# A change to a kernel

A Trainium2 kernel in Tile. Each change is traced through the code before it is run; then its result is given, and at the end why.

## The inputs

From the reference program:

~~~python
D_MODEL = 1024
BATCH = 1
SEQ = 2048
DEPTH = 1
N_META = 16
MIX_WIDTH = D_MODEL
POOL_WIDTH = MIX_WIDTH // 2
POOL_WINDOWS = (2, 4, 8, 16)
N_POOL_GROUPS = 4
POOL_GROUP = POOL_WIDTH // N_POOL_GROUPS
GLA_HEADS = 4
GLA_VDIM = MIX_WIDTH - POOL_WIDTH
GLA_HEAD_V = GLA_VDIM // GLA_HEADS
GLA_KDIM = GLA_VDIM // 2
GLA_HEAD_K = GLA_KDIM // GLA_HEADS
GATE_RANK = 16
GATE_NORMALIZER = 16.0
CHUNK = 64
N_GROUPS = 4
EXPERTS_PER_GROUP = 4
N_EXPERTS = N_GROUPS * EXPERTS_PER_GROUP
TOP_K_IN_GROUP = 2
EXPERT_HIDDEN = D_MODEL // 4
EPS = 1e-6
IN_COLS = POOL_WIDTH + 2 * GLA_KDIM + 2 * GLA_VDIM + GATE_RANK
SPLIT_POINTS = (POOL_WIDTH,
                POOL_WIDTH + GLA_KDIM,
                POOL_WIDTH + 2 * GLA_KDIM,
                POOL_WIDTH + 2 * GLA_KDIM + GLA_VDIM,
                POOL_WIDTH + 2 * GLA_KDIM + 2 * GLA_VDIM)
kernel_name = "hymba_pool_gla_hmoe_block"
_drawn_inputs = setup_inputs
def setup_inputs(seed: int = 0) -> dict:
    key = jax.random.key(seed)
    ks = jax.random.split(key, 20)
    n = jax.random.normal
    D = D_MODEL
    return {
        "x": n(ks[0], (BATCH, SEQ, D), jnp.float32),
        "meta_tokens": n(ks[1], (N_META, D), jnp.float32),
        "norm_mix_w": 1.0 + 0.05 * n(ks[2], (DEPTH, D), jnp.float32),
        "w_in": n(ks[3], (DEPTH, D, IN_COLS), jnp.float32) * D ** -0.5,
        "w_gate_up": n(ks[4], (DEPTH, GATE_RANK, GLA_KDIM), jnp.float32) * GATE_RANK ** -0.5,
        "b_gate": 0.1 * n(ks[5], (DEPTH, GLA_KDIM), jnp.float32),
        "gla_norm_w": 1.0 + 0.05 * n(ks[6], (DEPTH, GLA_HEAD_V), jnp.float32),
        "pool_w": n(ks[7], (DEPTH, N_POOL_GROUPS, POOL_GROUP, POOL_GROUP), jnp.float32) * POOL_GROUP ** -0.5,
        "pool_scale": 1.0 + 0.05 * n(ks[8], (DEPTH, POOL_WIDTH), jnp.float32),
        "w_out": n(ks[9], (DEPTH, MIX_WIDTH, D), jnp.float32) * MIX_WIDTH ** -0.5,
        "norm_ffn_w": 1.0 + 0.05 * n(ks[10], (DEPTH, D), jnp.float32),
        "w_router_group": n(ks[11], (DEPTH, D, N_GROUPS), jnp.float32) * D ** -0.5,
        "b_router_group": 0.01 * n(ks[12], (DEPTH, N_GROUPS), jnp.float32),
        "w_router_expert": n(ks[13], (DEPTH, D, N_EXPERTS), jnp.float32) * D ** -0.5,
        "b_router_expert": 0.01 * n(ks[14], (DEPTH, N_EXPERTS), jnp.float32),
        "w_expert_gate": n(ks[15], (DEPTH, N_EXPERTS, D, EXPERT_HIDDEN), jnp.float32) * D ** -0.5,
        "w_expert_up": n(ks[16], (DEPTH, N_EXPERTS, D, EXPERT_HIDDEN), jnp.float32) * D ** -0.5,
        "w_expert_down": n(ks[17], (DEPTH, N_EXPERTS, EXPERT_HIDDEN, D), jnp.float32) * EXPERT_HIDDEN ** -0.5,
        "final_norm_w": 1.0 + 0.05 * n(ks[18], (D,), jnp.float32),
    }
def setup_inputs(seed=0):
    import zlib
    import numpy as np
    out = dict(_drawn_inputs(seed))
    spreads = {}
    factors = {'b_router_group': 4.605, 'b_router_expert': 8.0}
    for name, (base, spread) in spreads.items():
        noise = np.random.default_rng([zlib.crc32(name.encode()), seed]).standard_normal(out[name].shape)
        drawn = base * np.exp(spread * noise) if base else spread * noise
        out[name] = __import__('jax').numpy.asarray(drawn.astype(out[name].dtype))
    for name, factor in factors.items():
        out[name] = (out[name] * factor).astype(out[name].dtype)
    return out
~~~

## The kernel

This version passes the check below. Parts that the changes do not touch are left out, as marked.

~~~python
import numpy as np
from contextlib import ExitStack
import concourse.bass as bass
import concourse.bacc as _bacc
import concourse.tile as _tile
from concourse import mybir
F32 = mybir.dt.float32
F32R = mybir.dt.float32r
BF = mybir.dt.bfloat16
I32 = mybir.dt.int32
AF = mybir.ActivationFunctionType
OP = mybir.AluOpType
AX = mybir.AxisListType
PSUM = bass.MemoryType.PSUM
DRAM = bass.MemoryType.DRAM
NT = 16
D = 1024
KB = 8
NMETA = 16
NE = 16
EPS = 1e-6
SCALE = 2.0 ** 26
CAP = 320
MEDIUM = 288
SMALL = 256
MID = 5
LARGE = 10
EARLY = 13
FIRST = 2
OOB = 4096.0
GB, RB = 6, 6
WRB = 5
def newton_rstd(nc, pool, name, ms, n, p=128, out=None):
    y = pool.tile([128, n], F32, name=f"{name}_y")[:p]
    t = pool.tile([128, n], F32, name=f"{name}_t")[:p]
    r = pool.tile([128, n], F32, name=f"{name}_r")[:p] if out is None else out
    nc.scalar.activation(y, ms, AF.Ln)
    nc.scalar.activation(y, y, AF.Exp, scale=-0.5)
    if n == 1:
        nc.vector.scalar_tensor_tensor(t, y, y, ms, op0=OP.mult, op1=OP.mult)
# ... lines 41 to 46 left out
def seed_rstd(nc, pool, ms, n, p=128):
    V = nc.vector
    y = pool.tile([128, n], F32, name="sr_y", bufs=3)[:p]
    t = pool.tile([128, n], F32, name="sr_t", bufs=3)[:p]
# ... lines 51 to 61 left out
def body(ctx, tc, I, O):
    nc = tc.nc
    V = nc.vector
    out = O["out"]
    per = ctx.enter_context(tc.tile_pool(name="per", bufs=1))
    dram = ctx.enter_context(tc.tile_pool(name="dram", bufs=1, space=DRAM))
    psum = ctx.enter_context(tc.tile_pool(name="psum", bufs=1, space=PSUM))
    raw = ctx.enter_context(tc.tile_pool(name="raw", bufs=3))
    c1 = ctx.enter_context(ExitStack())
    st = c1.enter_context(tc.tile_pool(name="st", bufs=1))
    we = c1.enter_context(tc.tile_pool(name="we", bufs=2))
    sl = c1.enter_context(tc.tile_pool(name="sl", bufs=1))
    wk = c1.enter_context(tc.tile_pool(name="wk", bufs=2))
    def bank(tag, shape=(128, 512)):
        return psum.tile(list(shape), F32, name=tag, bufs=2 if tag == "mm" else 1)
    def must_follow(ins, earlier):
        for o_ in earlier:
            tc.add_manual_dep(ins.ins, o_.ins.name,
                              mybir.DependencyInfo(mybir.DependencyClass.Sync, mybir.DependencyReason.DATA),
                              reason="rows written through indices")
    def queued_after(ins, earlier):
        tc.add_manual_dep(ins.ins, earlier.ins.name,
                          mybir.DependencyInfo(mybir.DependencyClass.NoSync, mybir.DependencyReason.DATA),
                          reason="order in the queue")
    def load_raw(src):
        r = raw.tile([128, 1024], F32, name="raw")
        nc.sync.dma_start(r, src)
        return r
    def split_scaled(hi, lo, src, s):
        return (nc.scalar.activation(hi, src, AF.Copy, scale=s),
                V.scalar_tensor_tensor(lo, src, s, hi.bitcast(F32), op0=OP.mult, op1=OP.subtract))
    def split(hi, lo, src, eng=None):
        return (nc.scalar.activation(hi, src, AF.Copy),
                (eng or V).tensor_tensor(lo, src, hi.bitcast(F32), op=OP.subtract))
    WP = [[per.tile([128, 1024], F32R, name=f"ws{k}{h}") for h in range(2)] for k in range(KB // 2)]
    WS = [[WP[k // 2][h][:, (k % 2) * 512:(k % 2) * 512 + 512] for h in range(2)] for k in range(KB)]
    WB = [[per.tile([128, 1060], F32R, name=f"wb{k}{h}") for h in range(2)] for k in range(KB)]
    nc.scalar.preload_act_table_set("natural_log_exp_and_others")
    X, R = {}, {}
    def load_x(t):
        xt = we.tile([128, KB, 128], F32, name="xt", bufs=1)
        nc.sync.dma_start(xt, I["xT"][t - 1])
        return xt
    def split_x(t, xt):
        c = slice(16 + 128 * ((t + 1) % 2), 144 + 128 * ((t + 1) % 2))
        X[t] = XH[:, :, c], XL[:, :, c]
        split(*X[t], xt)
    XM = st.tile([128, KB, 48], F32R, name="XM")
    XH = st.tile([128, KB, 272], F32R, name="XH")
    XL = st.tile([128, KB, 272], F32R, name="XL")
    vecs = per.tile([128, 3, KB], F32, name="vecs")
    nc.scalar.dma_start(vecs, I["vecs"])
    nm, nf, gn = vecs[:, 0, :], vecs[:, 1, :], vecs[:, 2, 0:1]
    ident = per.tile([128, 128], F32, name="ident")
# ... lines 116 to 118 left out
    caus_f = st.tile([128, 128], F32, name="caus_f")
# ... lines 120 to 123 left out
    def iota(name, n, step, base=0, pm=0, pool=per):
        a = pool.tile([128, n], F32, name=name)
        nc.gpsimd.iota(a, pattern=[[step, n]], base=base, channel_multiplier=pm, allow_small_or_imprecise_dtypes=True)
        return a
    iota16 = iota("iota16", 16, 1)
    FIXED = 2
    def by_expert(name, fixed, rest):
        a = sl.tile([128, 16], F32, name=name)
        nc.gpsimd.memset(a[:, :FIXED], fixed)
        nc.gpsimd.memset(a[:, FIXED:], rest)
        return a
# ... lines 135 to 141 left out
    counts = sl.tile([128, 16], F32, name="counts")
    place = per.tile([128, 16], F32, name="place")
    expert_at = per.tile([128, 16], I32, name="expert_at")
    desc4 = iota("desc4", 4, -1, base=4, pool=sl)
    tok_all = iota("tok_all", NT, 128, pm=1)
    ones_b = per.tile([128, 128], BF, name="ones_b")
    V.memset(ones_b, 1.0)
    before_b = per.tile([128, 128], BF, name="before_b")
    V.tensor_tensor(before_b, caus_f, ident, op=OP.subtract)
    sv_all = per.tile([128, NT, 8], F32, name="sv_all")
    nc.gpsimd.memset(sv_all, 0.0)
    tab = per.tile([128, 48, 8], I32, name="tab")
# ... lines 154 to 159 left out
    table = dram.tile([48 * 128, 8], I32, name="table")
    table_fill = nc.gpsimd.dma_start(table.rearrange("(p n) w -> p n w", n=48), tab)
    hn_dram = dram.tile([NT * 128, D], F32, name="hn_dram")
    oe = dram.tile([NT * 128, D], F32, name="oe")
    tab2 = dram.tile([128, 8], I32, name="tab2")
    y_dram = dram.tile([NT, 128, 512], F32, name="y_dram")
    reset = st.tile([128, 4, 64], F32, name="reset")
    V.memset(reset, 1.0)
    V.memset(reset[:, :, 0:1], 0.0)
    rstd_all = st.tile([128, NT + 1], F32, name="rstd_all")
    nrstd_all = st.tile([128, NT + 1], F32, name="nrstd_all")
    rl_all = sl.tile([128, NT, 20], F32, name="rl_all")
    r0 = st.tile([128, KB, 20], F32, name="r0")
    wgu = st.tile([17, 256], F32, name="wgu")
    bias_r = sl.tile([128, 20], F32, name="bias_r")
    wr = st.tile([128, KB, 20], F32, name="wr")
    wr2 = st.tile([128, KB, 52], F32R, name="wr2")
    pw = st.tile([128, 4, 128], F32, name="pw")
    scratch = [st.tile([128, 1536], F32, name="scr0"), st.tile([128, 1280], F32, name="scr1")]
# ... lines 179 to 182 left out
    UT = [a[:, 0:1088].rearrange("p (g t) -> p g t", g=4) for a in scratch]
    sc = st.tile([128, 4, 128], F32, name="sc")
    GA = [st.tile([17, 128], F32, name=f"ga{i}") for i in range(2)]
    S = [st.tile([128, 2, 128], F32, name=f"S{i}") for i in range(2)]
    acc = [sl.tile([128, 16], BF, name=f"acc{i}") for i in range(2)]
    rec = [sl.tile([128, 2, 8], I32, name=f"rec{i}") for i in range(3)]
# ... lines 189 to 196 left out
    def late_constants():
        nc.gpsimd.dma_start(wgu, I["wgu"])
        nc.gpsimd.dma_start(bias_r, I["rbias"].partition_broadcast(128))
        nc.gpsimd.dma_start(wr, I["wr"])
        nc.gpsimd.dma_start(pw, I["pw"])
        V.tensor_tensor(wr, wr, vecs[:, 1, :, None].to_broadcast([128, KB, 20]), op=OP.mult)
        V.tensor_tensor(pw, pw, vecs[:, 2, 1:5, None].to_broadcast([128, 4, 128]), op=OP.mult)
        V.tensor_copy(wr2[:, :, 20:32], iota16[:, None, 0:1].to_broadcast([128, KB, 12]))
        queued_after(split(wr2[:, :, 0:20], wr2[:, :, 32:52], wr)[0], marks[2])
    oe_ops, table_ops, out_ops = [], [], []
    marks = {}
    def load_rstd(t, load_after=(), square_after=None):
        n = 128 if t else NMETA
        xn = wk.tile([128, D], F32, name="xn")
        must_follow(nc.sync.dma_start(xn[:n], I["xn"][t - 1] if t else I["mn"]), load_after)
        sq = wk.tile([128, D], BF, name="sq", bufs=1)
        ss = wk.tile([128, 1], F32, name="ss")
        s_ = nc.scalar.activation(sq[:n], xn[:n], AF.Square, accum_out=ss[:n])
        if square_after:
            queued_after(s_, square_after)
        ms = wk.tile([128, 1], F32, name="ms")
        V.tensor_scalar(ms[:n], ss[:n], 1.0 / D, EPS, op0=OP.mult, op1=OP.add)
        r = newton_rstd(nc, wk, "rs", ms[:n], 1, n, rstd_all[:n, t:t + 1])
        V.tensor_scalar(nrstd_all[:n, t:t + 1], r, -1.0, None, op0=OP.mult)
    GROUPS = ((0, 0, 512), (1, 0, 512), (1, 512, 786), (1, 786, 1060))
    GROUPS_META = ((0, 0, 256), (1, 0, 264), (1, 264, 528))
    def proj_evac(t, i, p, after=None):
        def meta(dst, src):
            o_ = nc.scalar.activation(dst[:m], src[:m], AF.Copy, scale=rs)
            if after:
                must_follow(o_, after)
            V.scalar_tensor_tensor(dst[:m], src[32:48], rs, dst[:m], op0=OP.mult, op1=OP.add)
        m = 128 if t else NMETA
        rs = rstd_all[:m, t:t + 1]
        if i == 0:
            if t:
                kq = we.tile([128, 512], F32, name="kq")
                marks[t] = nc.scalar.activation(kq, p, AF.Copy, scale=rs)
                v = we.tile([128, 512], F32, name="v")
            else:
                kq = we.tile([128, 512], F32, name="kq0", tag="o2", bufs=1)
                meta(kq[:, :256], p[:, :256])
                v = wk.tile([128, 512], F32, name="v0", tag="y")
            g = we.tile([128, 16], F32, name="g") if t else kq[:, 256:272]
            G = e = None
            if t:
                G = wk.tile([128, 512], F32, name="G")
                e = we.tile([128, 512], F32, name="e", bufs=1)
# ... lines 245 to 254 left out
        if i == 1:
            nc.scalar.activation(v, p, AF.Copy, scale=rs)
            return
        a, b, o0 = (0, 258, 16) if i == 2 else (258, 512, 0)
        if i == 2:
            nc.scalar.activation(g, p[:, :16], AF.Copy, scale=rs)
        else:
            V.tensor_copy(rl_all[:, t - 1, :], p[:, 254:274])
        pr = p[:, o0:o0 + b - a]
        nc.scalar.activation(e[:, a:b], pr, AF.Exp, scale=nrstd_all[:, t:t + 1])
        V.tensor_scalar(e[:, a:b], e[:, a:b], 2.0 ** 60, 1.0, op0=OP.min, op1=OP.add)
        nc.scalar.activation(e[:, a:b], e[:, a:b], AF.Ln)
        nc.scalar.activation(e[:, a:b], e[:, a:b], AF.Exp, scale=-1.0)
        V.scalar_tensor_tensor(G[:, a:b], pr, rs, e[:, a:b], op0=OP.mult, op1=OP.mult)
    def proj_k(t, k, g, p):
# ... lines 270 to 281 left out
    def proj(t):
        for i, g in enumerate(GROUPS):
            p = bank(("mm", "mm", "m2", "mm")[i])
            for k in range(KB):
                proj_k(t, k, g, p)
            proj_evac(t, i, p)
# ... lines 288 to 292 left out
        after = None
# ... lines 294 to 305 left out
    def gla(t):
# ... lines 307 to 321 left out
        def wt(i):
            return scratch[0][:, i * 256:i * 256 + 256].rearrange("p (f t) -> p f t", f=2)[:, :, :n]
        la = wt(0)
        nc.scalar.activation(la, z, AF.Abs)
        nc.scalar.activation(la, la, AF.Exp, scale=-1.0)
        nc.scalar.activation(la, la, AF.Ln, bias=1.0)
        l2 = wt(1)
# ... lines 329 to 336 left out
        E1, E2, ke = wt(3), wt(4), wt(5)
        nc.scalar.activation(E1, b_, AF.Exp, scale=1.0 / 16.0)
        nc.scalar.activation(E2, b_, AF.Exp, scale=-1.0 / 16.0)
        if meta:
            V.tensor_mul(ke, tp[:, 0:2, :n], E2)
# ... lines 342 to 358 left out
        keT = we.tile([128, 2, 128], F32, name="keT", bufs=1)
        nc.scalar.activation(keT[:n], tk[:n], AF.Copy)
        if not meta:
            sp = bank("sp", (128, 4, 128))
            for f in range(2):
# ... lines 364 to 373 left out
        if t < NT:
# ... lines 375 to 377 left out
            if not meta:
                d2 = we.tile([128, 2], F32, name="d2")
# ... lines 380 to 390 left out
        o2 = we.tile([128, 4, 128], F32, name="o2", bufs=1)
        nc.scalar.activation(o2, o, AF.Square)
        so = we.tile([128, 4], F32, name="so")
        V.tensor_reduce(so, o2, axis=AX.X, op=OP.add)
        mo = we.tile([128, 4], F32, name="mo")
        V.tensor_scalar(mo, so, 1.0 / 128, EPS, op0=OP.mult, op1=OP.add)
        ro = newton_rstd(nc, we, "ro", mo, 4)
        y = wk.tile([128, 4, 128], F32, name="y")
# ... lines 399 to 402 left out
    def r0_part(jb):
        ps = bank("m2", (128, 256))
        for c in range(4):
            if c % 2 == 0:
                r = load_raw(I["woT"][jb, c // 2])
            h = wk.tile([128, 512], F32R, name="yh")
            l = wk.tile([128, 512], F32R, name="yL")
            queued_after(split(h, l, r[:, c % 2 * 512:c % 2 * 512 + 512])[0], marks[jb + 4])
            for d in range(2):
                k, cs = 2 * c + d, slice(d * 256, d * 256 + 256)
# ... lines 413 to 415 left out
        rt = we.tile([128, 256], F32, name="r0t", bufs=1)
# ... lines 417 to 423 left out
    def pool_weights():
        for k in range(KB):
            if k % 2 == 0:
                r = load_raw(I["wpool"][k // 2])
            split_scaled(WS[k][0], WS[k][1], r[:, k % 2 * 512:k % 2 * 512 + 512], nm[:, k:k + 1])
# ... lines 429 to 441 left out
    def load_pair(p):
        for t in (2 * p + 1, 2 * p + 2):
            split_x(t, load_x(t))
        rows = bank("tp")
        for t, c, n in ((0, 0, NMETA), (2 * p + 1, 16, 128), (2 * p + 2, 144, 128)):
            if t or not p:
                nc.tensor.transpose(rows[:, c:c + n], rstd_all[:n, t:t + 1].to_broadcast([n, 128]), ident[:n, :n])
        rb = we.tile([128, 272], F32, name="rb", bufs=1)
        c = 16 if p else 0
        nc.scalar.activation(rb[:, c:], rows[:, c:272], AF.Copy)
        X["rb"] = rb
    def load_rows(t):
        xn = wk.tile([128, D], F32, name="xn")
        nc.sync.dma_start(xn, I["xn"][t - 1])
        yl = we.tile([128, 512], F32, name="v")
        nc.sync.dma_start(yl, y_dram[t - 1])
        X[t] = xn, yl
# ... lines 459 to 475 left out
    def mix_y(t):
        yl = X[t][1]
        ty = bank("zg", (128, 4, 128))
        for b in range(4):
            nc.tensor.transpose(ty[:, b, :], yl[:, b * 128:(b + 1) * 128], ident)
        yh = wk.tile([128, 4, 128], F32R, name="yh")
        yL = wk.tile([128, 4, 128], F32R, name="yL")
        split(yh, yL, ty)
        X[t] = X[t] + (yh, yL)
    def pool_mix(t):
        if len(X[t]) == 2:
            mix_y(t)
        o = 128 * ((t + 1) % 2)
        ut = UT[(t - 1) // 2 % 2][:, :, o:o + 144]
        s2 = we.tile([128, 4, 144], F32, name="s2", tag="kq")
        V.tensor_add(s2[:, :, 2:144], ut[:, :, 2:144], ut[:, :, 1:143])
        s4 = we.tile([128, 3, 144], F32, name="s4", tag="e", bufs=1)
        V.tensor_add(s4[:, :, 4:144], s2[:, 1:4, 4:144], s2[:, 1:4, 2:142])
        s8 = we.tile([128, 2, 144], F32, name="s8", tag="keT", bufs=1)
        V.tensor_add(s8[:, :, 8:144], s4[:, 1:3, 8:144], s4[:, 1:3, 4:140])
        s16 = we.tile([128, 128], F32, name="s16", bufs=1)
        V.tensor_add(s16, s8[:, 1, 16:144], s8[:, 1, 8:136])
        pd = we.tile([128, 4, 128], F32, name="pd", tag="o2", bufs=1)
        for gi, sw in enumerate((s2[:, 0, 16:144], s4[:, 0, 16:144], s8[:, 0, 16:144], s16)):
            V.scalar_tensor_tensor(pd[:, gi, :], sw, 0.5 ** (gi + 1), ut[:, gi, 16:144], op0=OP.mult, op1=OP.subtract)
        ph = wk.tile([128, 4, 128], F32R, name="ph", tag="G")
        pl = wk.tile([128, 4, 128], F32R, name="pl", tag="y")
# ... lines 503 to 505 left out
    def out_proj(t, a):
        xn, _, yh, yL, ph, pl = X[t]
        if a == 0:
            OUT[t] = (wk.tile([128, 20], F32, name="lg"), wk.tile([128, 3], F32, name="s3"),
                      wk.tile([128, D], BF, name="sq", bufs=1))
# ... lines 511 to 524 left out
    def route_pick(t):
        T = lambda n, w, dt=F32: wk.tile([128, w], dt, name=n)
# ... lines 527 to 535 left out
        def first(out_, src, m):
            V.scalar_tensor_tensor(sc4, src, m, desc4, op0=OP.is_equal, op1=OP.mult)
            V.tensor_reduce(m4, sc4, axis=AX.X, op=OP.max)
            V.tensor_scalar(out_, sc4, m4, None, op0=OP.is_equal)
        V.tensor_reduce(gm, lg[:, 0:4], axis=AX.X, op=OP.max)
        first(ohg, lg[:, 0:4], gm)
        et = wk.tile([128, 4, 4], F32, name="et")
# ... lines 543 to 550 left out
        E = wk.tile([128, 2, 4, 4], F32, name="E")
# ... lines 552 to 555 left out
        A = T("A", 16, BF)
        V.tensor_tensor(A, Ef[:, 0], Ef[:, 1], op=OP.add)
        nc.scalar.activation(xn, xn, AF.Copy, scale=r)
        nc.scalar.dma_start(hn_dram[(t - 1) * 128:t * 128, :], xn)
        OUT[t] = lg, r, gm, m1, m2, Ef, A, xn
    def route_rest(t):
        T = lambda n, w, dt=F32: wk.tile([128, w], dt, name=n)
# ... lines 563 to 611 left out
        ix = T("ix", 2, I32)
        last = V.tensor_copy(ix, vv)
        V.scalar_tensor_tensor(den, p2, 1.0, sg, op0=OP.add, op1=OP.mult)
        V.reciprocal(w[:, 0:1], den)
# ... lines 616 to 625 left out
        for j in range(2):
# ... lines 627 to 631 left out
            table_ops.append(s_)
        oe_ops.append((-1, nc.gpsimd.dma_start(oe[i * 128:t * 128, :], xn)))
        if t == EARLY + 1:
            V.tensor_copy(acc[(i + 1) % 2], A)
        elif t < NT:
            V.tensor_tensor(acc[(i + 1) % 2], acc[i % 2], A, op=OP.add)
        V.tensor_copy(sv[:, 2:4], w)
# ... lines 639 to 648 left out
        V.tensor_copy(sv[:, 6:7], r)
        return last
    def rank_experts():
        n = NE - FIXED
        key = wk.tile([128, 16], F32, name="v16")
        V.scalar_tensor_tensor(key, counts, 16.0, iota16, op0=OP.mult, op1=OP.subtract)
        sq = wk.tile([128, 512], F32, name="sq", bufs=1)
# ... lines 656 to 664 left out
        at = wk.tile([128, 16], F32, name="t1")
        V.tensor_reduce(at[:, FIXED:], g, axis=AX.X, op=OP.add)
        V.tensor_copy(expert_at[:, FIXED:], at[:, FIXED:])
    DW = [[WB[4 + f][h][:, :1024] for h in range(2)] for f in range(2)]
# ... lines 669 to 676 left out
    def expert(e):
        if e < FIXED:
            return slice(e, e + 1)
        if e not in at_place:
            at_place[e] = nc.values_load(expert_at[0:1, e:e + 1], engines=(mybir.EngineType.SP,), min_val=0, max_val=NE - 1,
                                         skip_runtime_bounds_check_because="a permutation of the experts")
        return bass.ds(at_place[e], 1)
    def gate_slot(e, k):
        return WS[k] if e % 2 == 0 else [WB[k // 2][h][:, (k % 2) * 512:(k % 2) * 512 + 512] for h in range(2)]
    def load_chunks(n, pool=None):
        ops = []
        while len(chunks) < min(n, len(stream)):
            kind, e, i = stream[len(chunks)]
            if pool and len(chunks) % WRB % 2:
                r = pool.tile([128, 1024], F32, name="wr", bufs=WRB - 3)
            else:
                r = raw.tile([128, 1024], F32, name="raw")
            ops.append(nc.sync.dma_start(r, I["wgu_e" if kind == "g" else "wd_e"][expert(e), i][0]))
            chunks.append(r)
        return ops
    done = [0]
    def split_chunk(eng=None):
        r = chunks[done[0]]
        kind, e, i = stream[done[0]]
        done[0] += 1
        if kind == "d":
            hi, lo = DW[i]
        else:
            hi, lo = WP[i] if e % 2 == 0 else (WB[i][h][:, :1024] for h in range(2))
        return split(hi, lo, r, eng)
# ... lines 707 to 726 left out
    def rest_weights(ks):
        for k in ks:
            r = load_raw(I["wrest"][k])
            for c0, c1_, src, s in ((0, 512, r[:, :512], nm),
                                    (512, 528, wgr[:, k, :16], nm),
                                    (528, 1040, r[:, 512:1024], nm),
                                    (1040, 1060, wgr[:, k, 16:], nf)):
                ops = split_scaled(WB[k][0][:, c0:c1_], WB[k][1][:, c0:c1_], src, s[:, k:k + 1])
        return ops[:1]
# ... lines 736 to 739 left out
    for t in range(1, NT + 1):
        if 2 <= t < NT:
            split_x(t + 1, load_x(t + 1))
        if t > 2:
            proj(t)
        elif t == 1:
            gla(0)
        if 2 <= t < NT:
# ... lines 748 to 758 left out
    def before_block(b):
        out_weights((b,))
        if b == 3:
            mix_y(1)
# ... lines 763 to 765 left out
    for t in range(1, NT + 1):
        if t < NT:
            load_rows(t + 1)
        if t % 2 and t < NT - 1:
            pool_pair((t + 1) // 2)
            if t < NT - 3:
# ... lines 772 to 781 left out
        out_proj(t, 1)
        early = t % 2 and t < NT - 1
        if t > 1 and early:
            route_rest(t - 1)
        out_proj(t, 2)
        if not early:
            route_rest(t - 1)
        route_pick(t)
# ... lines 790 to 792 left out
    rank = per.tile([128, NT], F32, name="rank")
    fbase = per.tile([128, 1], F32, name="fbase")
    nbi = per.tile([128, 1], I32, name="nbi")
    def left_by(mk, j):
        sq = mk.tile([128, D // 2], F32, name="sq")
        who = sq[:, 256:512].rearrange("p (t e) -> p t e", t=NT)
        full, lev = sq[:, 112:112 + NT], sv_all[:, :, 4 + 3 * j]
        V.tensor_tensor(who, sv_all[:, :, j:j + 1].to_broadcast([128, NT, NE]), iota16[:, None, :].to_broadcast([128, NT, NE]),
                        op=OP.is_equal)
        V.tensor_tensor(who, who, place[:, None, :].to_broadcast([128, NT, NE]), op=OP.mult)
        V.tensor_reduce(full, who, axis=AX.X, op=OP.add)
        for at in (LARGE, MID):
            V.scalar_tensor_tensor(lev, full, float(at), lev, op0=OP.is_ge, op1=OP.add)
        V.tensor_scalar(lev, lev, 3.0, None, op0=OP.is_ge)
    def count_left(mk):
        sq = mk.tile([128, D // 2], F32, name="sq")
# ... lines 809 to 826 left out
    with ExitStack() as c2:
        me = c2.enter_context(tc.tile_pool(name="me", bufs=1, reuse_waits="tile"))
        mk = c2.enter_context(tc.tile_pool(name="mk", bufs=1, reuse_waits="tile"))
        xh0 = me.tile([128, KB, CAP], F32R, name="xh0")
        xl0 = me.tile([128, KB, CAP], F32R, name="xl0")
        xh1 = me.tile([128, 2, CAP], F32R, name="xh1")
        xl1 = me.tile([128, 2, CAP], F32R, name="xl1")
        XE = [[(xh0[:, k, :], xl0[:, k, :]) for k in range(KB)],
              [tuple(WB[6 + k // 3][h][:, (k % 3) * CAP:(k % 3 + 1) * CAP] for h in range(2)) for k in range(6)]
              + [(xh1[:, k, :], xl1[:, k, :]) for k in range(2)]]
        HB = me.tile([128, 2, 2 * CAP], F32R, name="HB")
        tab_e = me.tile([128, 2, 2, 8], I32, name="tab_e")
        hidden_done, evicted, low, scaled, high = [None], [None], [None], [None], [None]
        part = (0, 2, 1)
        JS = [(0, 1, 2) if e < LARGE else (0, 1) for e in range(NE)]
        FROM = [0 if e < MID else 32 if e < LARGE else 64 for e in range(NE)]
        ROWS = [(128, 128, 64 - c0) for c0 in FROM]
        COLS = [(64, 192, c0) for c0 in FROM]
        XG, RT = {0: {}, 1: {}}, {}
        def ind(out_, in_, idx, scatter, add=False):
            off = bass.IndirectOffsetOnAxis(ap=idx, axis=0)
            kw = {"compute_op": OP.add} if add else {}
            return nc.gpsimd.indirect_dma_start(
                out=out_, out_offset=off if scatter else None, in_=in_, in_offset=None if scatter else off,
                bounds_check=(out_ if scatter else in_).shape[0] - 1, oob_is_err=False, **kw)
        def col(e, j, w, f=False):
            return (tabf if f else tab)[:ROWS[e][j], NE * part[j] + e, w:w + 1]
        short = [me.tile([128, D], F32, name=f"xs{i}") for i in range(2)]
        for x in short:
            V.memset(x[64:128], 0.0)
        def row_tile(own=False):
            return mk.tile([128, D], F32, name="xr", bufs=RB) if own else me.tile([128, D], F32, name="xg", bufs=GB - 2)
        def gather(e):
            XG[e] = [row_tile(), row_tile(), short[e % 2]]
            return [ind(XG[e][j][:ROWS[e][j]], hn_dram, col(e, j, 0), False) for j in JS[e]]
        def transposes(e, k, js=None, after=None):
            js, cols, rows = js or JS[e], COLS[e], ROWS[e]
            p = bank(("tp", "zg")[k % 2])
            for j in sorted(js, key=lambda j: cols[j]):
                t_ = nc.tensor.matmul(p[:, cols[j]:cols[j] + 128], XG[e][j][:, k * 128:(k + 1) * 128], ident,
                                      start=True, stop=True, is_transpose=True, skip_group_check=True)
                if after:
                    must_follow(t_, [after])
            c0, c1_ = min(cols[j] for j in js), max(cols[j] + rows[j] for j in js)
            xh, xl = XE[e % 2][k]
            low[0] = split_scaled(xh[:, c0:c1_], xl[:, c0:c1_], p[:, c0:c1_], nf[:, k:k + 1])[1]
        def split_hidden(hb, h, c0, c1_):
            hi = hb[:, CAP:]
            nc.scalar.activation(hi[:, c0:c1_], h[:, c0:c1_], AF.Copy)
            o = max(c0, 64)
            hidden_done[0] = V.tensor_tensor(hb[:, o - 64:c1_ - 64], h[:, o:c1_], hi[:, o:c1_].bitcast(F32), op=OP.subtract)
            if c0 < 64:
                hidden_done[0] = V.tensor_tensor(hb[:, CAP - 64:CAP - c0], h[:, c0:64], hi[:, c0:64].bitcast(F32), op=OP.subtract)
        def gate_up(e, between):
            c0, c1_ = FROM[e], CAP
            for f in range(2):
                ps = []
                for b in range(2):
                    p = bank(("mm", "m2")[f * b])
                    c = slice(b * 256 + f * 128, b * 256 + f * 128 + 128)
                    for k in range(KB):
                        if k % 4 == 0:
                            between(f * 4 + b * 2 + k // 4)
                        wh, wl = gate_slot(e, k)[0][:, c], gate_slot(e, k)[1][:, c]
                        xh, xl = (x[:, c0:c1_] for x in XE[e % 2][k])
                        nc.tensor.matmul(p[:, c0:c1_], wh, xh, start=(k == 0), stop=False)
                        nc.tensor.matmul(p[:, c0:c1_], wh, xl, start=False, stop=False)
                        nc.tensor.matmul(p[:, c0:c1_], wl, xh, start=False, stop=(k == KB - 1))
                    ps.append(p)
                with tc.high_priority():
                    h = me.tile([128, CAP], F32, name="h")
                    nc.scalar.activation(h[:, c0:c1_], ps[0][:, c0:c1_], AF.Silu)
                    V.tensor_tensor(h[:, c0:c1_], ps[1][:, c0:c1_], h[:, c0:c1_], op=OP.mult)
                    split_hidden(HB[:, f], h, c0, c1_)
        gate_ops = [None] * KB
        def gate_rows(e, j, tag, between=None):
            n, p, c = ROWS[e][j], bank(tag), COLS[e][j]
            for k in range(KB):
                if between:
                    between(k)
                wh, wl = gate_slot(e, k)
                xh, xl = (x[:, c:c + n] for x in XE[e % 2][k])
                nc.tensor.matmul(p[:n], xh, wh, start=(k == 0), stop=False)
                nc.tensor.matmul(p[:n], xl, wh, start=False, stop=False)
                gate_ops[k] = nc.tensor.matmul(p[:n], xh, wl, start=False, stop=(k == KB - 1))
            return e, j, p
        def hidden_rows(e, j, p, after=None):
            n, o = ROWS[e][j], CAP + COLS[e][j]
            h = me.tile([128, CAP], F32, name="h")[:n, :256]
            nc.scalar.activation(h, p[:n, :256], AF.Silu)
            o_ = V.tensor_tensor(h, p[:n, 256:], h, op=OP.mult)
            if after:
                queued_after(o_, after)
            t = bank(("zg", "zg", "tp")[j], (128, 2, 256))
            for f in range(2):
                nc.tensor.transpose(t[:, f, :n], h[:, f * 128:f * 128 + 128], ident[:n, :n])
            high[0], hidden_done[0] = split(HB[:, :, o:o + n], HB[:, :, j * 128:j * 128 + n], t[:, :, :n])
        def add_oe(e, ins, gathers):
            for pe, o_ in oe_ops:
                if pe < 0 or (gathers and pe < e) or (not gathers and pe == 100 + e == 99 + NE):
                    must_follow(ins, [o_])
                else:
                    tc.declare_no_dep(ins.ins, o_.ins, reason="rows of other tokens")
            oe_ops.append((100 + e if gathers else e, ins))
        def down(e, js=None):
            js, rows, cols = js or JS[e], ROWS[e], COLS[e]
            ahead = e == NE - 1
            if e not in RT:
                RT[e] = short if e == LARGE else [row_tile(True) for j in JS[e]]
            tags = ("sp", "o", "ds", "m2") if e >= LARGE else ("sp", "o", "ds", "tp", "zg", "m2") if e else ("mm", "mm", "ds", "m2", "ds", "m2")
            units = [(j, a, bank(tags[2 * j + a])) for j in js for a in range(2)]
            def mms(u, f):
                j, a, p = u
                c = slice(a * 512, a * 512 + 512)
                dh, dl = DW[f][0][:, c], DW[f][1][:, c]
                o = CAP + cols[j]
                hh, hl = HB[:, f, o:o + rows[j]], HB[:, f, j * 128:j * 128 + rows[j]]
                if j < 2:
                    p = p[:rows[j]]
                    nc.tensor.matmul(p, hh, dh, start=(f == 0), stop=False)
                    nc.tensor.matmul(p, hl, dh, start=False, stop=False)
                    nc.tensor.matmul(p, hh, dl, start=False, stop=(f == 1))
                else:
                    nc.tensor.matmul(p, HB[:, f, CAP - 64:CAP + 64], dh, start=(f == 0), stop=False, skip_group_check=True)
                    nc.tensor.matmul(p[:rows[2]], hh, dl, start=False, stop=(f == 1), skip_group_check=True)
            def evac(u):
                j, a, p = u
                n, c = rows[j], slice(a * 512, a * 512 + 512)
                x, w = RT[e][j][:n, c], col(e, j, 3, True)
                if ahead:
                    V.scalar_tensor_tensor(x, p[:n], w, x, op0=OP.mult, op1=OP.add)
                    sq = mk.tile([128, D], BF, name="sq")
                    nc.scalar.activation(sq[:n, c], x, AF.Square, accum_out=SL[e % 2][:n, j, a:a + 1])
                    if (e, j) == (NE - 1, 0):
                        V.tensor_tensor(short[0][:, c], x, fw[:, c], op=OP.mult)
                else:
                    evicted[0] = nc.scalar.activation(x, p[:n], AF.Copy, scale=w)
                if j == 2:
                    V.scalar_tensor_tensor(x, p[128 - n:], w, x, op0=OP.mult, op1=OP.add)
                x = RT[e][j]
                if a and e < NE - 1:
                    add_oe(e, ind(oe, x[:n], col(e, j, 1), True, add=not ahead), False)
                if a and e and not ahead:
                    add_oe(e, ind(x[:n], oe, col(e, j, 2), False, add=True), True)
                if a and (e, j) == (NE - 1, 1):
                    for i in range(2):
                        finish_row(e, i)
            for u in units:
                mms(u, 0)
            for u in units:
                mms(u, 1)
                evac(u)
        def square(e, j, after=None):
            n = ROWS[e][j]
            sq = mk.tile([128, D], BF, name="sq")
            s_ = nc.scalar.activation(sq[:n], RT[e][j][:n], AF.Square, accum_out=SS[e % 2][:n, part[j]:part[j] + 1])
            if after:
                queued_after(s_, after)
            else:
                must_follow(s_, hidden_done)
        def scale_out(e, j, r):
            n, x = ROWS[e][j], RT[e][j]
            o_ = V.scalar_tensor_tensor(x[:n], x[:n], r[:n], fw[:n], op0=OP.mult, op1=OP.mult)
            store(e, j, x)
            return o_
        def store(e, j, x):
            s_ = ind(out, x[:ROWS[e][j]], col(e, j, 2), True)
            for o_ in out_ops:
                tc.declare_no_dep(s_.ins, o_.ins, reason="rows of other tokens")
            out_ops.append(s_)
        def finish(e, after=None):
            ms = mk.tile([128, 3], F32, name="ms", bufs=2)
            o_ = V.scalar_tensor_tensor(ms, SS[e % 2], SCALE / D, tabf.rearrange("p (j e) w -> p j e w", e=NE)[:, :, e, 4], op0=OP.mult, op1=OP.add)
            if after:
                queued_after(o_, after)
            r = seed_rstd(nc, mk, ms, 3)
            return [lambda j=j: scale_out(e, j, r[:, part[j]:part[j] + 1]) for j in JS[e]]
        def finish_row(e, j):
            n = ROWS[e][j]
            q = SL[e % 2][:n, j]
            ms = mk.tile([128, 1], F32, name="msl", bufs=3)[:n]
            V.tensor_scalar(ms, q[:, 0:1], SCALE / D, col(e, j, 4, True), op0=OP.mult, op1=OP.add)
            V.scalar_tensor_tensor(ms, q[:, 1:2], SCALE / D, ms, op0=OP.mult, op1=OP.add)
            r = seed_rstd(nc, mk, ms, 1, n)
            if (e, j) != (NE - 1, 0):
                return scale_out(e, j, r)
            x = short[0]
            nc.scalar.activation(x, x, AF.Copy, scale=r)
            store(e, j, x)
        by_place = tab.rearrange("p (j e) w -> p j e w", e=NE)
        table_by = table.rearrange("(p j e) w -> p j e w", j=3, e=NE)
        def load_places(lo, hi, which):
            must_follow(nc.sync.dma_start(by_place[:, :, lo:hi], table_by[:, :, which]), table_ops)
        def fix_words(lo, hi, at):
            n = hi - lo
            w = tabf.rearrange("p (j e) w -> p j e w", e=NE)[:, :, lo:hi]
            sq = mk.tile([128, D // 2], F32, name="sq")
            eq = sq[:, :3 * n * NE].rearrange("p (j e x) -> p j e x", j=3, e=n)
            second = sq[:, 384:384 + 3 * n].rearrange("p (j e) -> p j e", j=3)
            full = [128, 3, n, NE]
            V.tensor_tensor(eq, w[:, :, :, 5:6].to_broadcast(full), iota16[:, None, None, :].to_broadcast(full), op=OP.is_equal)
            V.tensor_tensor(eq, eq, at[:, None, None, :].to_broadcast(full), op=OP.mult)
            V.tensor_reduce(second, eq, axis=AX.X, op=OP.add)
            V.tensor_tensor(second, second, iota16[:, None, lo:hi].to_broadcast([128, 3, n]), op=OP.is_lt)
            V.scalar_tensor_tensor(by_place[:, :, lo:hi, 2], second, -OOB, w[:, :, :, 6], op0=OP.mult, op1=OP.add)
            V.tensor_scalar(second, second, OOB, -OOB, op0=OP.mult, op1=OP.add)
            V.tensor_tensor(by_place[:, :, lo:hi, 1], second, w[:, :, :, 6], op=OP.add)
        table_rows = table.rearrange("(p n) w -> p n w", n=48)
        s_ = nc.gpsimd.dma_start(tab_e, table_rows.rearrange("p (j e) w -> p j e w", e=NE)[:, 0:2, 0:2])
        must_follow(s_, table_ops[:2 * EARLY])
        for o_ in table_ops[2 * EARLY:]:
            tc.declare_no_dep(s_.ins, o_.ins, reason="other slots")
        for e in range(2):
            for j in (0, 2):
                XG[e][j] = short[e] if j == 2 else row_tile()
                ind(XG[e][j][:ROWS[e][j]], hn_dram[:EARLY * 128], tab_e[:ROWS[e][j], part[j], e, 0:1], False)
        for e in range(2):
            XG[e][1] = row_tile()
# ... lines 1045 to 1055 left out
        for e in range(FIXED, NE):
            load_places(e, e + 1, expert(e))
        first_rows = [ind(XG[e][1], hn_dram, col(e, 1, 0), False) for e in range(2)]
        gather(2)
        fw = mk.tile([128, D], F32, name="fw")
        must_follow(nc.sync.dma_start(fw, I["fnw"].partition_broadcast(128)), first_rows)
        SL = [mk.tile([128, 2, 2], F32, name=f"SL{i}") for i in range(2)]
        SS = [mk.tile([128, 3], F32, name=f"SS{i}") for i in range(2)]
        for i in range(2):
            V.memset(SS[i], 1.0)
        def early_rest(k):
            if k < 2:
                for op in split_chunk():
                    must_follow(op, [routed])
            if k in (1, 2):
                hidden_rows(*early[k - 1])
            if k >= 4:
                for i in range(2 * k - 8, 2 * k - 6):
                    transposes(0, i, (1,))
        early_1 = [gate_rows(1, 0, "sp"), gate_rows(1, 2, "o", early_rest)]
        fix_words(0, FIXED, iota16)
        down(0, (0, 2))
        for e in range(NE):
            def between(i):
                if e + 1 < NE and i % 2 == 0:
                    for k in range(i, i + 2):
                        transposes(e + 1, k, None if e else (1,))
                if e == 1 and i in (2, 6):
                    fix_words(*((2, 9) if i == 2 else (9, 16)), place)
                if e == 0:
                    if i == 0:
                        for op in load_chunks(10 + WRB, mk):
                            must_follow(op, first_rows)
                else:
                    if done[0] < len(stream) and (i < 2 if e == NE - 1 else i in (0, 1, 2, 3, 4, 6)):
                        gate = stream[done[0]][0] == "g"
                        for op in split_chunk():
                            if gate:
                                must_follow(op, hidden_done)
                        load_chunks(done[0] + WRB, mk)
                if e > LARGE + 1 and i == 2:
                    for scale in finish(e - 2, low[0]):
                        scaled[0] = scale()
                if e == NE - 1 and i == 1:
                    RT[e] = [row_tile(True) for j in JS[e]]
                    for j in JS[e]:
                        add_oe(e, ind(RT[e][j][:ROWS[e][j]], oe, col(e, j, 0), False), True)
            if e == NE - 1:
                first = gate_rows(e, 0, "mm", between)
                rest = []
                def between_last(k):
                    if k == 1:
                        with tc.high_priority():
                            hidden_rows(*first, scaled[0])
                    if k == 2:
                        for j in JS[e - 1]:
                            square(e - 1, j, high[0])
                        rest.extend(finish(e - 1, hidden_done[0]))
                        rest.pop(0)()
                second = gate_rows(e, 1, "mm", between_last)
                with tc.high_priority():
                    hidden_rows(*second)
                queued_after(rest[0](), hidden_done[0])
                down(e, (0,))
                down(e, (1,))
                break
            if e > 1:
                gate_up(e, between)
            else:
                late_rows = gate_rows(e, 1, "mm", between)
                for todo in (early_1 if e else []) + [late_rows]:
                    hidden_rows(*todo)
            if e + 3 < NE:
                gather(e + 3)
            late = e > LARGE
            if e > 1 and not late:
                for j in JS[e - 1]:
                    square(e - 1, j)
            down(e, None if e else (1,))
            if late:
                for j in JS[e - 1]:
                    square(e - 1, j, evicted[0])
            elif e > 1:
                for scale in finish(e - 1):
                    scale()
            if e in (3, 5):
                left_by(mk, (e - 3) // 2)
            if e == 7:
                count_left(mk)
    nb = nc.values_load(nbi[0:1, 0:1], min_val=0, max_val=NT, skip_runtime_bounds_check_because="a sum of sixteen zeros and ones")
    with tc.For_i(0, nb) as _:
        with ExitStack() as c3:
            fk = c3.enter_context(tc.tile_pool(name="fk", bufs=1))
            rinit = fk.tile([128, 8], I32, name="rinit")
            rif = rinit.bitcast(F32)
            V.memset(rinit, 0)
            V.memset(rinit[:, 1:2], int(OOB))
            V.memset(rif[:, 6:7], 1.0)
            nc.gpsimd.dma_start(tab2, rinit)
            rc = fk.tile([128, NT, 8], I32, name="rc2")
            rf = rc.bitcast(F32)
            for c in range(2):
                V.tensor_copy(rc[:, :, c], tok_all)
                V.tensor_copy(rf[:, :, 2 + c], sv_all[:, :, c])
                V.tensor_copy(rf[:, :, 4 + c], sv_all[:, :, 2 + c])
                V.tensor_copy(rf[:, :, 6 + c], sv_all[:, :, 5 + c])
            ixf = fk.tile([128, NT], F32, name="ixf")
            in_ = fk.tile([128, NT], F32, name="in_")
            V.tensor_scalar(ixf, rank, fbase, None, op0=OP.subtract)
            V.tensor_scalar(in_, ixf, 0.0, None, op0=OP.is_ge)
            V.tensor_mul(in_, in_, sv_all[:, :, 4])
            V.tensor_scalar(in_, in_, -1.0e6, 1.0e6, op0=OP.mult, op1=OP.add)
            ixi = fk.tile([128, NT], I32, name="ixi")
            V.scalar_tensor_tensor(ixi, ixf, 0.0, in_, op0=OP.max, op1=OP.add)
            V.tensor_scalar(fbase, fbase, 128.0, None, op0=OP.add)
            for t in range(NT):
                nc.gpsimd.indirect_dma_start(
                    out=tab2, out_offset=bass.IndirectOffsetOnAxis(ap=ixi[:, t:t + 1], axis=0),
                    in_=rc[:, t, :], in_offset=None, bounds_check=127, oob_is_err=False)
            ti = fk.tile([128, 8], I32, name="ti")
            tf = ti.bitcast(F32)
            nc.gpsimd.dma_start(ti, tab2)
            x = fk.tile([128, D], F32, name="fx")
            nc.gpsimd.indirect_dma_start(
                out=x, out_offset=None, in_=hn_dram, in_offset=bass.IndirectOffsetOnAxis(ap=ti[:, 0:1], axis=0),
                bounds_check=NT * 128 - 1, oob_is_err=False)
            cw = fk.tile([128, 16], F32, name="cw")
            cv = fk.tile([128, 16], F32, name="cv")
            V.tensor_scalar(cw, iota16, tf[:, 2:3], tf[:, 4:5], op0=OP.is_equal, op1=OP.mult)
            V.tensor_scalar(cv, iota16, tf[:, 3:4], tf[:, 5:6], op0=OP.is_equal, op1=OP.mult)
            V.tensor_add(cw, cw, cv)
            V.tensor_scalar(cw, cw, tf[:, 7:8], None, op0=OP.mult)
            xT = fk.tile([128, KB, 128], F32, name="fxT")
            for k in range(KB):
                p = bank(("tp", "zg")[k % 2])
                nc.tensor.transpose(p[:, :128], x[:, k * 128:(k + 1) * 128], ident)
                nc.scalar.activation(xT[:, k, :], p[:, :128], AF.Copy, scale=nf[:, k:k + 1])
            for e in range(16):
                wg = fk.tile([128, KB, 512], F32, name="fwg", bufs=2)
                for k in range(KB):
                    nc.sync.dma_start(wg[:, k, :], I["wgu_e"][e, k // 2, :, k % 2 * 512:k % 2 * 512 + 512])
                wd = fk.tile([128, 2, D], F32, name="fwd", bufs=2)
                nc.sync.dma_start(wd, I["wd_e"][e].rearrange("f p d -> p f d"))
                hT = fk.tile([128, 2, 128], F32, name="fhT", bufs=2)
                for f in range(2):
                    ps = []
                    for b in range(2):
                        p = bank(("mm", "m2")[f * b])
                        for k in range(KB):
                            c0 = b * 256 + f * 128
                            nc.tensor.matmul(p[:, :128], wg[:, k, c0:c0 + 128], xT[:, k, :], start=(k == 0), stop=(k == KB - 1))
                        ps.append(p)
                    nc.scalar.activation(hT[:, f, :], ps[0][:, :128], AF.Silu)
                    V.tensor_tensor(hT[:, f, :], ps[1][:, :128], hT[:, f, :], op=OP.mult)
                for a in range(2):
# ... lines 1211 to 1215 left out
            ft = fk.tile([128, D], F32, name="ft")
            ss = fk.tile([128, 1], F32, name="fss")
# ... lines 1218 to 1257 left out
def kernel(**inputs):
# ... lines 1259 to 1261 left out
    for name, a in layout(inputs).items():
        arrays[f"in_{name}_dram"] = a
        aps[name] = nc.dram_tensor(f"in_{name}_dram", a.shape, mybir.dt.from_np(a.dtype), kind="ExternalInput").ap()
    out = nc.dram_tensor("out_0_dram", (1, NT * 128, D), F32, kind="ExternalOutput").ap()
# ... lines 1266 to 1271 left out
~~~

## The check

Each version is built for the chip and then run in the instruction-level simulator with its race detector on. The run must end, and the outputs must be finite and agree with the reference within bounds. A version can fail by a data race, a semaphore race, a deadlock, NaN or inf, wrong values, a read of memory that it has not written, or a refusal by the build. The simulator fills memory that was never written with NaN and refuses most reads of bytes that still belong to an earlier tile. Tile gives a tile its slot at its first write; tiles of one tag take their slots in the order in which the code first writes them, while other ready work may be reordered; a deadlock over slots is found when the kernel is built. The race detector takes semaphore waits and drains, with what follows from them, as order. Queue order serves between TensorE's matmuls and transposes, except in the row-tile case below; on another engine it does not order a compute instruction's write after an earlier compute instruction's read, whatever the distance. It also counts as data races, when nothing orders them, two engines on one PSUM bank and 32-partition quadrant, reads included; two matmuls from different row tiles of one tiling mode into one bank and quadrant; and two Pool instructions in which different Q7 cores both read or both write the same 16 partitions, the cores being counted from each operand's start partition. A wait on an engine's compute instruction covers its earlier compute instructions. Most reads of SBUF or PSUM bytes last written under another tensor's name are refused, padding included.

## Change 1, to the kernel above

~~~diff
--- before.py
+++ after.py
@@ -928,7 +928,7 @@
                 else:
                     tc.declare_no_dep(ins.ins, o_.ins, reason="rows of other tokens")
             oe_ops.append((100 + e if gathers else e, ins))
-        def down(e, js=None):
+        def down(e, js=None, behind=None):
             js, rows, cols = js or JS[e], ROWS[e], COLS[e]
             ahead = e == NE - 1
             if e not in RT:
@@ -965,7 +965,11 @@
                     V.scalar_tensor_tensor(x, p[128 - n:], w, x, op0=OP.mult, op1=OP.add)
                 x = RT[e][j]
                 if a and e < NE - 1:
-                    add_oe(e, ind(oe, x[:n], col(e, j, 1), True, add=not ahead), False)
+                    stored = behind() if behind and j == JS[e][-1] else None
+                    to_oe = ind(oe, x[:n], col(e, j, 1), True, add=not ahead)
+                    if stored:
+                        queued_after(to_oe, stored)
+                    add_oe(e, to_oe, False)
                 if a and e and not ahead:
                     add_oe(e, ind(x[:n], oe, col(e, j, 2), False, add=True), True)
                 if a and (e, j) == (NE - 1, 1):
@@ -1128,14 +1132,22 @@
             if e + 3 < NE:
                 gather(e + 3)
             late = e > LARGE
+            amid = MID < e < LARGE
             if e > 1 and not late:
-                for j in JS[e - 1]:
+                for j in JS[e - 1][:2 if amid else 3]:
                     square(e - 1, j)
-            down(e, None if e else (1,))
+            def store_last():
+                square(e - 1, JS[e - 1][-1], evicted[0])
+                n, last = len(out_ops), oe_ops[-1][1]
+                for scale in finish(e - 1):
+                    scale()
+                queued_after(out_ops[n], last)
+                return out_ops[-1]
+            down(e, None if e else (1,), store_last if amid else None)
             if late:
                 for j in JS[e - 1]:
                     square(e - 1, j, evicted[0])
-            elif e > 1:
+            elif e > 1 and not amid:
                 for scale in finish(e - 1):
                     scale()
             if e in (3, 5):
~~~

### Trace

1. The diff, hunk by hunk.
- Hunk 1: `down` gains the argument `behind`.
- Hunk 2: in `evac`, at `a == 1` and `j == JS[e][-1]`, `behind()` runs before the scatter-add `to_oe`; `queued_after(to_oe, stored)` is added. Touches `oe`, `oe_ops`, the Pool queue.
- Hunk 3: `amid = MID < e < LARGE`; for those experts only two `square` calls precede `down`. The third `square`, `finish` and the three `scale` calls move into `store_last`. Touches `RT[e - 1]` (tag "xr", `bufs=RB`), `SS`, tags "sq", "ms", "sr_y", "sr_t", `out`, `out_ops`. No PSUM bank, shape or engine assignment changes.

2. Which trips change. `MID = 5`, `LARGE = 10`, so `amid` holds for e = 6, 7, 8, 9. There `JS[e]` and `JS[e - 1]` are `(0, 1, 2)`, and `late` is false. For other e, `[:3]` keeps the whole tuple and `behind` is None; e = 10 squares and finishes expert 9 as before. `store_last` is called inside the same trip, so its `e` is current.

3. Traced order for e = 6. `square(5, 0)`, `square(5, 1)`; `RT[6]` is three new "xr" tiles; six units, `mms(u, 0)` for all; then `mms(u, 1)` and `evac(u)` for (0,0), (0,1), (1,0), (1,1), (2,0), (2,1). Units (0,1) and (1,1) each issue a scatter-add and a gather-add. In (2,1): the ScalarE eviction sets `evicted[0]`, VectorE adds `p[128 - n:]`, then `store_last` traces `square(5, 2, evicted[0])`, `finish(5)` and stores for j = 0, 1, 2, then `to_oe` and the last gather-add. `behind` fires once per trip, since only one unit has `a == 1` and `j == 2`.

4. Is there a slot cycle on "xr"? `RB = 6`, three tiles per expert: `RT[5]` and `RT[6]` are live together and fill six slots. The first write of `RT[6][j]` needs a slot of `RT[4]`, released by the stores of `finish(4)`, traced after `down(5)` and before `down(6)`. For e = 7, `RT[7]` needs the slots of `RT[5]`, released by the stores in `store_last` of trip 6, which are traced earlier. For e = 9, `RT[9]` needs `RT[7]`, stored in trip 8. For e = 10, `RT[10]` is `short`; e = 11 takes two slots of `RT[8]`, stored in trip 9. Inside one trip, `store_last` waits on evictions into `RT[e]`, which for their slots wait only on the previous trip's stores. Every release precedes its taker.

5. The small tags. `square` allocates "sq" in `mk` (one slot, shared with `left_by`, `count_left`, `fix_words` and the `ahead` branch of `evac`). The moved `square(5, 2)` takes it after `square(5, 1)`, whose tile has no later reader. `count_left` at e = 7 is traced after `down(7)`, so it takes the slot afterwards; its body is left out. "ms" has `bufs=2`, "sr_y" and "sr_t" have `bufs=3`, still one `finish` per trip; most of `seed_rstd` is left out. The moved calls add no live tile.

6. Do the manual edges form a cycle? `square(5, 2)` follows `evicted[0]`, both on ScalarE, traced just before. `last = oe_ops[-1][1]` is the gather-add of unit (1,1) of expert 6, since `to_oe` of (2,1) is not yet appended. `out_ops[n]` is the first store, and it follows `last`; both are `ind` calls on `nc.gpsimd`. `to_oe` follows `out_ops[-1]`, the store of `RT[5][2]`. Each edge points to an instruction traced earlier. The chain eviction (2,1), square, finish, scale, store, `to_oe`, gather-add runs one way: the evictions need PSUM units and "xr" slots, none of which wait on `to_oe` of this trip.

7. The third square loses `must_follow(s_, hidden_done)`, because `after` is given. What did that wait cover? The square reads `RT[5][2][:n]`, writes `sq` and column `part[2] = 1` of `SS[(e - 1) % 2]`. Its input was last written by the direct-destination gather-add `ind(x[:n], oe, ...)` of trip 5, whose SBUF output is a plain tile access that Tile orders with a semaphore. `SS[1]` was last read by `finish(3)`, also a plain tile access. None of these three buffers is written or read by `split_hidden`, which touches `h` and `HB`. The dropped wait carried timing only.

8. Values of `SS`. `finish(5)` reads all three columns of `SS[1]`. Columns 0 and 2 come from squares traced before `down(6)`, column 1 from the square two lines above `finish` in `store_last`. Rows: `FROM[5] = 32`, `ROWS[5] = (128, 128, 32)`, so column 1 is written on 32 rows; the rest hold earlier squares or the `memset` to 1.0, and are finite. `SS[1]` is next written by `square(7, 0)` in trip 8, after that read. For e = 9, `finish(8)` uses `SS[0]`, and expert 9's squares go to `SS[1]`. Same numbers as before the move.

9. Data of `RT[e - 1]`. `scale_out` scales in place and stores. For e = 7, `RT[6][2]` gets its gather-add as the final step of `down(6)`, traced after `store_last` of trip 6 and before `square(6, 2)` in trip 7. The in-place scale of `RT[5][j]` follows the scatter `to_oe` that read it in trip 5, a write after read on a tile that Tile tracks. The name `x` in `evac` is untouched, as `scale_out` binds its own.

10. `oe` ordering. `add_oe` sees the same list in the same order; `store_last` only reads `oe_ops`. A gather of expert e still has `must_follow` on every scatter with `pe < e`. The Trainium skill, "DMA: Bandwidth & Descriptors", warns that DMAs on one queue are not ordered, so the new NoSync edges give no completion order. Is any needed? Stores read `RT[e - 1]` and write `out`; `to_oe` reads `RT[e]` and accumulates into `oe`. They share only reads of `tab`, so no bytes conflict.

11. Index words. `store` reads `col(e - 1, j, 2)` and `finish` reads word 4 of `tabf`; `fix_words` for places 2 to 15 is traced at e = 1, long before trip 6. Moving a store earlier within its trip reads settled words. Among stores, `declare_no_dep` applies in the same sequence.

12. PSUM. Unit (2,1) uses bank "m2": ScalarE reads `p[:n]`, VectorE reads `p[128 - n:]` and the same `x`, unchanged. The moved instructions touch no bank.

13. Weighing. No fault follows from the printed lines: slots release before they are taken, all edges point backward, values are unchanged. The riskiest new access is `square(e - 1, 2, evicted[0])` reading `RT[e - 1][2]` without the `hidden_done` wait; the tracked write `ind(x[:n], oe, col(e, j, 2), False, add=True)` into that tile orders it. A residual risk is a build-time deadlock from the new queue edges against six full "xr" slots. The forecast is a pass.

Verdict before the run: it passes the check (chance of passing: 88 in 100).

### Result

The version failed with a data race.

~~~text
RaceCondition: Single-core race (core 0)
READ(xr_10756) without proper synchronization with prior op WRITE(xr_10756) that updates DMASW5_49 to 304, but this READ only waited on DMASW5_49 >= 288. Both are SDMA packets (numbered per (queue, engine) ring, over the whole run, in the order their producers registered them): prior is packets on SWDGE queue 0 (qPoolDynamic) engines 0,1,2,3,4,5,6,7,8,9,10,11,12,13,14,15 (#149 on engine 0); current is packets on SWDGE queue 0 (qPoolDynamic) engines 0,1,2,3,4,5,6,7,8,9,10,11,12,13,14,15 (#153 on engine 0): same ring (engine 0), but no packet from #149 up to (not including) #153 carries DMB, and [cut]
Prior Instruction I-10849 :  PL DMACopy wait:S[DVE_49]>=2224 out=[dt.float32@xr_10756_set:[[1024, 32], [1, 1024]]] in=[dt.float32@oe_164_set:[[1024, 2048], [1, 1024]], dt.int32@tab_155_set+178:[[384, 32], [1, 1]], R[Pool_val_2047_10847]] queue=qPoolDynamic mode=Copy oob_is_err=False cce_op=AluOpType.add single_packet=False ant_dge_precooked=False  update:S[DMASW5_49]+=16
Current Instruction I-10846 :  PL DMACopy wait:S[DMASW1_49]>=304 out=[dt.float32@oe_164_set:[[1024, 2048], [1, 1024]]] in=[dt.float32@xr_10756_set:[[1024, 32], [1, 1024]], dt.int32@tab_155_set+177:[[384, 32], [1, 1]], R[Pool_val_2047_10844]] queue=qPoolDynamic mode=Copy oob_is_err=False cce_op=AluOpType.add single_packet=False ant_dge_precooked=False  update:S[DMASW1_49]+=16
~~~

## Trying a fix

Both instructions use `xr_10756`, 32 rows. Word 177 = 22 * 8 + 1 and 22 = 16 * `part[2]` + 6: I-10846 is the scatter `to_oe` of expert 6, j = 2. Word 178 makes I-10849 its gather-add, traced later but run first: packet #149 against #153, likely with the three stores between. The scatter waited on DMASW5_49 only to 288; the gather brings it to 304. The message is cut after DMB.

For `pe == e`, `add_oe` calls `declare_no_dep` on this pair, dropping the shared tile's order too. Trace order had sufficed, until `queued_after(to_oe, stored)` held back the scatter alone. The gather must follow `to_oe`. An exception inside `add_oe` supplies that for experts 6 to 9, avoids declaring the pair independent, and keeps the stores ahead.

~~~diff
--- before.py
+++ after.py
@@ -922,7 +922,7 @@
                 nc.tensor.transpose(t[:, f, :n], h[:, f * 128:f * 128 + 128], ident[:n, :n])
             high[0], hidden_done[0] = split(HB[:, :, o:o + n], HB[:, :, j * 128:j * 128 + n], t[:, :, :n])
-        def add_oe(e, ins, gathers):
+        def add_oe(e, ins, gathers, reader=None):
             for pe, o_ in oe_ops:
-                if pe < 0 or (gathers and pe < e) or (not gathers and pe == 100 + e == 99 + NE):
+                if o_ is reader or pe < 0 or (gathers and pe < e) or (not gathers and pe == 100 + e == 99 + NE):
                     must_follow(ins, [o_])
                 else:
@@ -972,5 +972,5 @@
                     add_oe(e, to_oe, False)
                 if a and e and not ahead:
-                    add_oe(e, ind(x[:n], oe, col(e, j, 2), False, add=True), True)
+                    add_oe(e, ind(x[:n], oe, col(e, j, 2), False, add=True), True, to_oe if stored else None)
                 if a and (e, j) == (NE - 1, 1):
                     for i in range(2):
~~~

The gather of j = 2 now has a Sync edge to the scatter, so it cannot pass it in the Pool queue, and its write waits until the scatter has read the tile. Four edges are added, one each for experts 6 to 9, all pointing to earlier instructions; no tile or slot is added. The remaining risk is a second race among the moved stores, which the first fault could have hidden, or a build-time deadlock from the new edges around the six "xr" slots. A pass is likely. Chance of passing: 85 in 100.

The patched version passed the check.

The run confirms that the order of gather and scatter was the fault; the patched version was not run on a chip. The edge cures it for experts 6 to 9 and keeps the stores ahead of the scatter. A Sync edge makes the gather wait for the scatter's completion, more than one ring needs, so the two cannot overlap. Every other scatter and gather-add on one tile still relies on queue order.

## Why change 1 failed

The rule is the ring's: a later packet's write follows an earlier packet's read, but a read after an earlier write is not ordered. The Trainium skill, "DMA: Bandwidth & Descriptors", agrees. Read-first queue order therefore protected the pair before the change, without a wait.

`fix_words` sets words 1 and 2 of a row 4096 apart, so no row is in range for both DMAs. Harm on a chip is unlikely (not run).

The trace in hindsight. Step 6 went wrong: "The chain eviction (2,1), square, finish, scale, store, `to_oe`, gather-add runs one way". The last link was taken from traced order. No edge held the gather-add behind `to_oe` or behind `stored`; the patched version adds the first of these.

Step 10 opened `add_oe` but stopped at "`add_oe` sees the same list in the same order". It compared the stores with `to_oe` and concluded "no bytes conflict". It never compared `to_oe` with the gather-add on the next lines, though both use `x[:n]`. Evaluating the printed condition for that pair would have shown the freed edge.

Step 13 named the third `square` as the riskiest access, and its claim that no fault follows from the printed lines is false.

To carry over. When a change delays an instruction with a new ordering edge, list every later-traced instruction that `declare_no_dep` has freed from it and check whether the two share bytes that either of them writes. Unless another edge orders it, such a pair keeps its order only by scheduling, and the undelayed one can be issued first.
